# TensorE issue order in the opening phase: the two index-key units and the first key/value/index-query unit split into high products first, low products after

A Trainium2 kernel in raw Bass, reviewed for correctness before it was run.

## The reference

~~~python
import jax, jax.numpy as jnp
from jax import lax
import numpy as np
D_MODEL = 1024
BATCH = 1
SEQ = 256
DEPTH = 2
HEAD_DIM = 64
A_HEADS = 8
A_KV_HEADS = 2
A_WIDTH = A_HEADS * HEAD_DIM
A_KV_WIDTH = A_KV_HEADS * HEAD_DIM
IDX_HEADS = 4
IDX_DIM = 64
IDX_SCALE = (IDX_HEADS * IDX_DIM) ** -0.5
TOPK_MAX = 256
POOL_WINDOWS = (2, 4, 8, 16)
POOL_GROUP = 128
POOL_WIDTH = POOL_GROUP * len(POOL_WINDOWS)
EVEN_MIX_WIDTH = A_WIDTH + POOL_WIDTH
EVEN_IN_COLS = A_WIDTH + 2 * A_KV_WIDTH + IDX_HEADS * IDX_DIM + IDX_DIM + IDX_HEADS + POOL_WIDTH
C_HEADS = 16
C_WIDTH = C_HEADS * HEAD_DIM
D_FF = -(-8 * D_MODEL // (3 * 256)) * 256
N_EVEN = (DEPTH + 1) // 2
N_ODD = DEPTH // 2
Q_BLOCK = 128
EPS = 1e-6
def rms_norm(x, g):
    x32 = x.astype(jnp.float32)
    y = x32 * lax.rsqrt(jnp.mean(x32 * x32, axis=-1, keepdims=True) + EPS)
    return (y * g.astype(jnp.float32)).astype(x.dtype)
def to_blocks(a):
    b, t = a.shape[:2]
    a = a.reshape((b, t // Q_BLOCK, Q_BLOCK) + a.shape[2:])
    return jnp.moveaxis(a, 1, 0)
def from_blocks(a):
    a = jnp.moveaxis(a, 0, 1)
    return a.reshape((a.shape[0], a.shape[1] * a.shape[2]) + a.shape[3:])
def dsa_attention(q, k, v, q_idx, k_idx, w_idx):
    b, t = q.shape[:2]
    n_sel = min(TOPK_MAX, t // 4)
    rep = A_HEADS // A_KV_HEADS
    key_pos = jnp.arange(t)
    gather = jax.vmap(lambda kv, ids: kv[ids])
    def block(args):
        qb, qib, wb, start = args
        q_pos = start + jnp.arange(Q_BLOCK)
        causal = key_pos[None, :] <= q_pos[:, None]
        rel = jax.nn.relu(jnp.einsum('bthd,bsd->bths', qib, k_idx).astype(jnp.float32))
        score = jnp.einsum('bths,bth->bts', rel, wb.astype(jnp.float32)) * IDX_SCALE
        score = jnp.where(causal[None], score, -jnp.inf)
        _, sel = lax.top_k(score, n_sel)
        k_sel = gather(k, sel)
        v_sel = gather(v, sel)
        valid = sel <= q_pos[None, :, None]
        qg = qb.reshape(b, Q_BLOCK, A_KV_HEADS, rep, HEAD_DIM)
        logits = jnp.einsum('btgrd,btkgd->btgrk', qg, k_sel).astype(jnp.float32) * (HEAD_DIM ** -0.5)
        logits = jnp.where(valid[:, :, None, None, :], logits, -jnp.inf)
        p = jax.nn.softmax(logits, axis=-1).astype(v.dtype)
        o = jnp.einsum('btgrk,btkgd->btgrd', p, v_sel)
        return o.reshape(b, Q_BLOCK, A_WIDTH)
    starts = jnp.arange(t // Q_BLOCK) * Q_BLOCK
    out = lax.map(block, (to_blocks(q), to_blocks(q_idx), to_blocks(w_idx), starts))
    return from_blocks(out)
def multiscale_pool(u, pool_w, pool_scale):
    b, t, _ = u.shape
    groups = u.astype(jnp.float32).reshape(b, t, len(POOL_WINDOWS), POOL_GROUP)
    c0 = jnp.pad(jnp.cumsum(groups, axis=1), ((0, 0), (1, 0), (0, 0), (0, 0)))
    pos = jnp.arange(1, t + 1, dtype=jnp.float32)
    outs = []
    for g, w in enumerate(POOL_WINDOWS):
        cg = c0[:, :, g]
        hi = cg[:, 1:]
        lo = jnp.pad(cg[:, :t + 1 - w], ((0, 0), (w - 1, 0), (0, 0)))
        count = jnp.minimum(pos, float(w))[None, :, None]
        outs.append((hi - lo) / count - groups[:, :, g])
    mixed = jnp.stack(outs, axis=2)
    y = jnp.einsum('btgc,gcd->btgd', mixed, pool_w.astype(jnp.float32))
    return (y.reshape(b, t, POOL_WIDTH) * pool_scale.astype(jnp.float32)).astype(u.dtype)
def stick_breaking_attention(q, k, v):
    b, t = q.shape[:2]
    key_pos = jnp.arange(t)
    def block(args):
        qb, start = args
        q_pos = start + jnp.arange(Q_BLOCK)
        strict = key_pos[None, :] < q_pos[:, None]
        z = jnp.einsum('bthd,bshd->bhts', qb, k).astype(jnp.float32) * (HEAD_DIM ** -0.5)
        brk = jnp.where(strict, jax.nn.softplus(z), 0.0)
        later = jnp.pad(brk[..., 1:], ((0, 0), (0, 0), (0, 0), (0, 1)))
        remain = lax.cumsum(later, axis=3, reverse=True)
        log_a = jax.nn.log_sigmoid(z) - remain
        a = jnp.where(strict, jnp.exp(log_a), 0.0).astype(v.dtype)
        o = jnp.einsum('bhts,bshd->bthd', a, v)
        return o.reshape(b, Q_BLOCK, C_WIDTH)
    starts = jnp.arange(t // Q_BLOCK) * Q_BLOCK
    out = lax.map(block, (to_blocks(q), starts))
    return from_blocks(out)
def even_mixer(h, w_in, w_out, q_g, k_g, pool_w, pool_scale):
    b, t, _ = h.shape
    proj = h @ w_in
    sizes = [A_WIDTH, A_KV_WIDTH, A_KV_WIDTH, IDX_HEADS * IDX_DIM, IDX_DIM, IDX_HEADS]
    offsets = np.cumsum(sizes).tolist()
    q, k, v, qi, ki, wi, u = jnp.split(proj, offsets, axis=-1)
    q = rms_norm(q.reshape(b, t, A_HEADS, HEAD_DIM), q_g)
    k = rms_norm(k.reshape(b, t, A_KV_HEADS, HEAD_DIM), k_g)
    v = v.reshape(b, t, A_KV_HEADS, HEAD_DIM)
    attn = dsa_attention(q, k, v, qi.reshape(b, t, IDX_HEADS, IDX_DIM), ki, wi)
    pooled = multiscale_pool(u, pool_w, pool_scale)
    return jnp.concatenate([attn, pooled], axis=-1) @ w_out
def odd_mixer(h, w_qkv, w_out):
    b, t, _ = h.shape
    q, k, v = jnp.split((h @ w_qkv).reshape(b, t, 3, C_HEADS, HEAD_DIM), 3, axis=2)
    o = stick_breaking_attention(q[:, :, 0], k[:, :, 0], v[:, :, 0])
    return o @ w_out
def swiglu(h, w1, w3, w2):
    return (jax.nn.silu(h @ w1) * (h @ w3)) @ w2
def first_inputs(seed: int = 0) -> dict:
    key = jax.random.key(seed)
    ks = jax.random.split(key, 16)
    f32 = jnp.float32
    def dense(k, shape):
        return jax.random.normal(k, shape, f32) * (shape[-2] ** -0.5)
    def gain(k, shape, s):
        return 1.0 + s * jax.random.normal(k, shape, f32)
    return {
        'x': jax.random.normal(ks[0], (BATCH, SEQ, D_MODEL), f32),
        'norm_mix_g': gain(ks[1], (DEPTH, D_MODEL), 0.05),
        'norm_ffn_g': gain(ks[2], (DEPTH, D_MODEL), 0.05),
        'ev_w_in': dense(ks[3], (N_EVEN, D_MODEL, EVEN_IN_COLS)),
        'ev_w_out': dense(ks[4], (N_EVEN, EVEN_MIX_WIDTH, D_MODEL)),
        'ev_q_norm_g': gain(ks[5], (N_EVEN, HEAD_DIM), 0.05),
        'ev_k_norm_g': gain(ks[6], (N_EVEN, HEAD_DIM), 0.05),
        'ev_pool_w': dense(ks[7], (N_EVEN, len(POOL_WINDOWS), POOL_GROUP, POOL_GROUP)),
        'ev_pool_scale': gain(ks[8], (N_EVEN, POOL_WIDTH), 0.1),
        'od_w_qkv': dense(ks[9], (N_ODD, D_MODEL, 3 * C_WIDTH)),
        'od_w_out': dense(ks[10], (N_ODD, C_WIDTH, D_MODEL)),
        'ffn_w1': dense(ks[11], (DEPTH, D_MODEL, D_FF)),
        'ffn_w3': dense(ks[12], (DEPTH, D_MODEL, D_FF)),
        'ffn_w2': dense(ks[13], (DEPTH, D_FF, D_MODEL)),
    }
def first_block(x, norm_mix_g, norm_ffn_g, ev_w_in, ev_w_out, ev_q_norm_g, ev_k_norm_g,
              ev_pool_w, ev_pool_scale, od_w_qkv, od_w_out, ffn_w1, ffn_w3, ffn_w2):
    for layer in range(DEPTH):
        i = layer // 2
        h = rms_norm(x, norm_mix_g[layer])
        if layer % 2 == 0:
            x = x + even_mixer(h, ev_w_in[i], ev_w_out[i], ev_q_norm_g[i], ev_k_norm_g[i],
                               ev_pool_w[i], ev_pool_scale[i])
        else:
            x = x + odd_mixer(h, od_w_qkv[i], od_w_out[i])
        h = rms_norm(x, norm_ffn_g[layer])
        x = x + swiglu(h, ffn_w1[layer], ffn_w3[layer], ffn_w2[layer])
    return x
DEPTH_2 = 1
RET_HEADS = 4
RET_DK = 128
RET_DV = 256
RET_CHUNK = 128
ROPE_BASE = 10000.0
MOBA_HEADS = 8
MOBA_DH = 64
MOBA_BLOCK = 256
MOBA_TOPK = 3
MOBA_QBLOCK = 64
FFN_HIDDEN = ((8 * D_MODEL + 3 * 256 - 1) // (3 * 256)) * 256
RET_QK = RET_HEADS * RET_DK
RET_V = RET_HEADS * RET_DV
MOBA_W = MOBA_HEADS * MOBA_DH
IN_SPLITS = (RET_QK, RET_QK, RET_V, RET_V, MOBA_W, MOBA_W, MOBA_W, D_MODEL, D_MODEL)
IN_COLS = sum(IN_SPLITS)
RMS_EPS = 1e-6
GN_EPS = 1e-5
NEG = -1e30
def rmsnorm(x, w):
    xf = x.astype(jnp.float32)
    y = xf * lax.rsqrt(jnp.mean(xf * xf, axis=-1, keepdims=True) + RMS_EPS)
    return (y * w.astype(jnp.float32)).astype(x.dtype)
def rotary(x, pos):
    half = x.shape[-1] // 2
    inv = ROPE_BASE ** (-jnp.arange(half, dtype=jnp.float32) / half)
    ang = pos.astype(jnp.float32)[:, None] * inv[None, :]
    cos = jnp.cos(ang)[None, :, None, :].astype(x.dtype)
    sin = jnp.sin(ang)[None, :, None, :].astype(x.dtype)
    x1, x2 = x[..., :half], x[..., half:]
    return jnp.concatenate([x1 * cos - x2 * sin, x2 * cos + x1 * sin], axis=-1)
def retention(q, k, v):
    B, S, H, _ = q.shape
    dv = v.shape[-1]
    C = RET_CHUNK
    NC = S // C
    dt = q.dtype
    def chunks(t):
        return t.reshape(B, NC, C, H, t.shape[-1]).transpose(0, 3, 1, 2, 4)
    qc, kc, vc = chunks(q), chunks(k), chunks(v)
    lg = jnp.log1p(-jnp.exp2(-5.0 - jnp.arange(H, dtype=jnp.float32)))
    idx = jnp.arange(C, dtype=jnp.float32)
    diff = idx[:, None] - idx[None, :]
    dmat = jnp.where(diff >= 0, jnp.exp(jnp.maximum(diff, 0.0)[None] * lg[:, None, None]), 0.0).astype(dt)
    xi = jnp.exp((idx + 1.0)[None, :] * lg[:, None]).astype(dt)
    zeta = jnp.exp((C - 1.0 - idx)[None, :] * lg[:, None]).astype(dt)
    g_chunk = jnp.exp(C * lg).astype(dt)
    scores = jnp.einsum('bhcnd,bhcmd->bhcnm', qc, kc) * dmat[None, :, None]
    o_inner = jnp.einsum('bhcnm,bhcme->bhcne', scores, vc)
    upd = jnp.einsum('bhcmd,bhcme->bhcde', kc * zeta[None, :, None, :, None], vc)
    upd = jnp.moveaxis(upd, 2, 0)
    def step(state, u):
        return g_chunk[None, :, None, None] * state + u, state
    _, r_prev = lax.scan(step, jnp.zeros_like(upd[0]), upd)
    r_prev = jnp.moveaxis(r_prev, 0, 2)
    o_cross = jnp.einsum('bhcnd,bhcde->bhcne', qc * xi[None, :, None, :, None], r_prev)
    o = (o_inner + o_cross).transpose(0, 2, 3, 1, 4).reshape(B, S, H, dv)
    of = o.astype(jnp.float32)
    mu = jnp.mean(of, axis=-1, keepdims=True)
    var = jnp.mean(jnp.square(of - mu), axis=-1, keepdims=True)
    o = ((of - mu) * lax.rsqrt(var + GN_EPS)).astype(dt)
    return o.reshape(B, S, H * dv)
def gather_blocks(blocks, sel):
    return jax.vmap(jax.vmap(lambda bl, ix: bl[ix]))(blocks, sel)
def moba_attention(q, k, v):
    B, S, H, dh = q.shape
    BLK, QB = MOBA_BLOCK, MOBA_QBLOCK
    sp = ((S + BLK - 1) // BLK) * BLK
    pad = ((0, 0), (0, sp - S), (0, 0), (0, 0))
    qh = jnp.pad(q, pad).transpose(0, 2, 1, 3)
    kh = jnp.pad(k, pad).transpose(0, 2, 1, 3)
    vh = jnp.pad(v, pad).transpose(0, 2, 1, 3)
    nb = sp // BLK
    kb = kh.reshape(B, H, nb, BLK, dh)
    vb = vh.reshape(B, H, nb, BLK, dh)
    kbar = jnp.mean(kb, axis=3)
    topk = min(MOBA_TOPK, nb)
    scale = dh ** -0.5
    n_qb = sp // QB
    def one_block(qi):
        start = qi * QB
        blk = start // BLK
        qb = lax.dynamic_slice_in_dim(qh, start, QB, axis=2)
        gate = jnp.einsum('bhqd,bhnd->bhqn', qb, kbar).astype(jnp.float32)
        gate = jnp.where(jnp.arange(nb)[None, None, None, :] < blk, gate, NEG)
        _, sel = lax.top_k(gate, topk)
        valid = sel < blk
        ks = gather_blocks(kb, sel)
        vs = gather_blocks(vb, sel)
        s_sel = jnp.einsum('bhqd,bhqkjd->bhqkj', qb, ks).astype(jnp.float32) * scale
        s_sel = jnp.where(valid[..., None], s_sel, NEG).reshape(B, H, QB, topk * BLK)
        k_own = lax.dynamic_index_in_dim(kb, blk, axis=2, keepdims=False)
        v_own = lax.dynamic_index_in_dim(vb, blk, axis=2, keepdims=False)
        s_own = jnp.einsum('bhqd,bhjd->bhqj', qb, k_own).astype(jnp.float32) * scale
        qpos = start + jnp.arange(QB)
        kpos = blk * BLK + jnp.arange(BLK)
        s_own = jnp.where(kpos[None, :] <= qpos[:, None], s_own, NEG)
        p = jax.nn.softmax(jnp.concatenate([s_sel, s_own], axis=-1), axis=-1)
        p_sel = p[..., :topk * BLK].reshape(B, H, QB, topk, BLK).astype(v.dtype)
        p_own = p[..., topk * BLK:].astype(v.dtype)
        return (jnp.einsum('bhqkj,bhqkjd->bhqd', p_sel, vs)
                + jnp.einsum('bhqj,bhjd->bhqd', p_own, v_own))
    out = lax.map(one_block, jnp.arange(n_qb))
    out = out.transpose(1, 0, 3, 2, 4).reshape(B, sp, H * dh)
    return out[:, :S]
def second_inputs(seed: int = 0) -> dict:
    key = jax.random.key(seed)
    ks = jax.random.split(key, 12)
    def w(k, shape, fan_in):
        return jax.random.normal(k, shape, jnp.float32) * fan_in ** -0.5
    def gain(k, shape):
        return 1.0 + 0.02 * jax.random.normal(k, shape, jnp.float32)
    return {
        "x": jax.random.normal(ks[0], (BATCH, SEQ, D_MODEL), jnp.float32),
        "norm1_w": gain(ks[1], (DEPTH_2, D_MODEL)),
        "w_in": w(ks[2], (DEPTH_2, D_MODEL, IN_COLS), D_MODEL),
        "q_norm_w": gain(ks[3], (DEPTH_2, MOBA_DH)),
        "k_norm_w": gain(ks[4], (DEPTH_2, MOBA_DH)),
        "w_ret_out": w(ks[5], (DEPTH_2, RET_V, D_MODEL), RET_V),
        "w_moba_out": w(ks[6], (DEPTH_2, MOBA_W, D_MODEL), MOBA_W),
        "w_o": w(ks[7], (DEPTH_2, D_MODEL, D_MODEL), D_MODEL),
        "norm2_w": gain(ks[8], (DEPTH_2, D_MODEL)),
        "w_ffn_gate": w(ks[9], (DEPTH_2, D_MODEL, FFN_HIDDEN), D_MODEL),
        "w_ffn_up": w(ks[10], (DEPTH_2, D_MODEL, FFN_HIDDEN), D_MODEL),
        "w_ffn_down": w(ks[11], (DEPTH_2, FFN_HIDDEN, D_MODEL), FFN_HIDDEN),
    }
def second_block(x, norm1_w, w_in, q_norm_w, k_norm_w, w_ret_out, w_moba_out, w_o,
              norm2_w, w_ffn_gate, w_ffn_up, w_ffn_down):
    B, S, _ = x.shape
    pos = jnp.arange(S)
    split_points = [int(v) for v in np.cumsum(IN_SPLITS)[:-1]]
    for l in range(DEPTH_2):
        h = rmsnorm(x, norm1_w[l])
        proj = h @ w_in[l]
        rq, rk, rv, rg, mq, mk, mv, ga, gb = jnp.split(proj, split_points, axis=-1)
        rq = rotary(rq.reshape(B, S, RET_HEADS, RET_DK), pos)
        rk = rotary(rk.reshape(B, S, RET_HEADS, RET_DK), pos) * (RET_DK ** -0.5)
        rv = rv.reshape(B, S, RET_HEADS, RET_DV)
        ret = jax.nn.silu(rg) * retention(rq, rk, rv)
        a = ret @ w_ret_out[l]
        mq = rmsnorm(mq.reshape(B, S, MOBA_HEADS, MOBA_DH), q_norm_w[l])
        mk = rmsnorm(mk.reshape(B, S, MOBA_HEADS, MOBA_DH), k_norm_w[l])
        mv = mv.reshape(B, S, MOBA_HEADS, MOBA_DH)
        b = moba_attention(mq, mk, mv) @ w_moba_out[l]
        mix = jax.nn.sigmoid(ga) * a + jax.nn.sigmoid(gb) * b
        x = x + mix @ w_o[l]
        h2 = rmsnorm(x, norm2_w[l])
        f = (jax.nn.silu(h2 @ w_ffn_gate[l]) * (h2 @ w_ffn_up[l])) @ w_ffn_down[l]
        x = x + f
    return x
def setup_inputs(seed=0):
    out = dict(first_inputs(seed))
    for name, value in second_inputs(seed + 1).items():
        if name != "x":
            out[name + "_2"] = value
    return out
def reference(
    x, norm_mix_g, norm_ffn_g, ev_w_in, ev_w_out, ev_q_norm_g, ev_k_norm_g, ev_pool_w,
    ev_pool_scale, od_w_qkv, od_w_out, ffn_w1, ffn_w3, ffn_w2, norm1_w_2, w_in_2, q_norm_w_2,
    k_norm_w_2, w_ret_out_2, w_moba_out_2, w_o_2, norm2_w_2, w_ffn_gate_2, w_ffn_up_2,
    w_ffn_down_2,
):
    x = first_block(
        x, norm_mix_g, norm_ffn_g, ev_w_in, ev_w_out, ev_q_norm_g, ev_k_norm_g, ev_pool_w,
        ev_pool_scale, od_w_qkv, od_w_out, ffn_w1, ffn_w3, ffn_w2,
    )
    return second_block(
        x, norm1_w_2, w_in_2, q_norm_w_2, k_norm_w_2, w_ret_out_2, w_moba_out_2, w_o_2,
        norm2_w_2, w_ffn_gate_2, w_ffn_up_2, w_ffn_down_2,
    )
_drawn_inputs = setup_inputs
def setup_inputs(seed=0):
    import zlib
    import numpy as np
    out = dict(_drawn_inputs(seed))
    spreads = {}
    factors = {'ev_q_norm_g': 5.926,
     'ev_k_norm_g': 5.84,
     'norm1_w_2': 6.104,
     'q_norm_w_2': 8.0,
     'k_norm_w_2': 8.0,
     'norm2_w_2': 5.477}
    for name, (base, spread) in spreads.items():
        noise = np.random.default_rng([zlib.crc32(name.encode()), seed]).standard_normal(out[name].shape)
        drawn = base * np.exp(spread * noise) if base else spread * noise
        out[name] = __import__('jax').numpy.asarray(drawn.astype(out[name].dtype))
    for name, factor in factors.items():
        out[name] = (out[name] * factor).astype(out[name].dtype)
    return out
~~~

## The kernel before

This version passed the check below.

Parts that the change does not touch are left out, as marked.

~~~python
from contextlib import ExitStack
import concourse.bass as bass
from concourse import mybir
import numpy as np
F32 = mybir.dt.float32
F32R = mybir.dt.float32r
ALU = mybir.AluOpType
ACT = mybir.ActivationFunctionType
AX_X = mybir.AxisListType.X
P = 128
SEQ = 256
NT = SEQ // P
D = 1024
KD = D // P
HD = 64
FF = 2816
FC = 256
FSTEPS = FF // FC
EPS = 1e-6
GN_EPS = 1e-5
N_SEL = 64
IDX_HEADS = 4
IDX_SCALE = (IDX_HEADS * HD) ** -0.5
QK_SCALE = HD ** -0.5
RET_HEADS = 4
RET_DV = 256
RET_SCALE = 128 ** -0.5
MASKED = -(2.0 ** 100)
TAKEN = -(2.0 ** 127)
TRI = P + SEQ
UNIT = 2048
RING = 3
SETS = SET_A, SET_B, SET_C = (0, 1), (2, 3), (4, 5)
TALL_MID = (2, 3, 4, 5)
TALL_ENDS, TALL_SPLIT = (6, 7, 0, 1), (0, 1, 4, 5)
XT_BANKS = ((6, 7), (2, 3))
E_LB, M_LB = (0, 1), ((4, 5), (6, 7))
KW_BANK, KW_T_BANK = 4, 5
PT_BANK = 6
PAIRS = FIRST_PAIR, SECOND_PAIR, THIRD_PAIR, LAST_PAIR = (2, 4, 7, 9)
PLAIN = (0, 1, 6)
DVE_SUMS = (1, 2, 4)
# ... lines 43 to 54 left out
FFN_ORDER = ffn_order()
FFN_UNITS = len(FFN_ORDER)
FFN_AT = {name: i for i, name in enumerate(FFN_ORDER)}
DOWNS = [name[1] for name in FFN_ORDER if name[0] == "D"]
DOWN_SEQ = {c: i for i, c in enumerate(DOWNS)}
CONST_COLS = {}
# ... lines 61 to 65 left out
CONST_N = _at
# ... lines 67 to 97 left out
def program(nc, x, norm_mix_g, norm_ffn_g, ev_w_in, ev_w_out, ev_q_norm_g, ev_k_norm_g, ev_pool_w,
# ... lines 99 to 118 left out
    KI_COLS = HD + IDX_HEADS
    ki, kvqi = (wide_src(w0, 1024, KI_COLS, k0) for k0 in (0, 4)), (wide_src(w0, 512, 512, k0) for k0 in (0, 4))
    FIRST_KVQI, U_KVQI = 1, 2
    units += [src for both in zip(ki, kvqi) for src in both]
    U_POOL = add_wide(w0, 1024 + KI_COLS)
    U_Q = add_wide(w0, 0)
    U_EOUT = add_tall(ev_w_out[0], (2, 3, 0, 1))
    U_FFN = [add_ffn()]
    U_QKV = [add_wide(od_w_qkv[0], 1024 * part + 512 * half)
             for part, half in ((0, 0), (1, 0), (0, 1), (1, 1), (2, 0), (2, 1))]
    U_OOUT = add_tall(od_w_out[0], range(4))
# ... lines 130 to 133 left out
    PAIR_ORDER = (1, 5, 6, 2, 3, 7, 4)
# ... lines 135 to 145 left out
    U_GA = {i: U_P2[P2_PAIR] + m for m, i in enumerate(PAIR_ORDER)}
    GA_COLS = P2_COLS[P2_PAIR], P2_COLS[P2_PAIR + 1]
    U_MOBA = add_tall(w_moba_out_2[0], range(2))
    U_RET = add_tall(w_ret_out_2[0], range(4))
    U_WO = add_tall(w_o_2[0], range(4))
    U_FFN.append(add_ffn())
    N_UNITS = len(units)
# ... lines 153 to 157 left out
    RING_UNITS = [n for n in range(N_UNITS) if in_ring(n)]
    RING_AT = {n: m for m, n in enumerate(RING_UNITS)}
    FFN_W = [(ffn_w1[0], ffn_w3[0], ffn_w2[0]), (ffn_w1[1], ffn_w3[1], ffn_w2[1]),
             (w_ffn_gate_2[0], w_ffn_up_2[0], w_ffn_down_2[0])]
    NORM_G = [norm_mix_g[0], norm_ffn_g[0], norm_mix_g[1], norm_ffn_g[1], norm1_w_2[0], None, norm2_w_2[0]]
    NORMS = [k for k in range(7) if NORM_G[k] is not None]
    FFN_NORM = (1, 3, 6)
    with ExitStack() as ctx:
        def sb(name, shape, dt=F32):
            return ctx.enter_context(nc.sbuf_tensor(name, shape, dt))
        def sem(name):
            return ctx.enter_context(nc.semaphore(name))
# ... lines 170 to 182 left out
        DECAY_AT = CONST_COLS["decay"][0]
# ... lines 184 to 188 left out
        psum = ctx.enter_context(nc.psum_tensor("psum", [P, 8, 512], F32))
# ... lines 190 to 217 left out
        FIRST_XT_BANKS = (4, 0, 1, 5, 6, 7, 2, 3)
        FIRST_GAIN_BANK = FIRST_XT_BANKS[KD - 1]
        junk = arena[:, 13 * 1024:14 * 1024]
        TALLS = {u: i + 1 for i, u in enumerate((U_EOUT, U_FFN[0], U_OOUT, U_FFN[1], U_MOBA, U_RET, U_WO, U_FFN[2]))}
# ... lines 222 to 242 left out
        SOFTMAX_END = take.at
# ... lines 244 to 270 left out
        A_RING = 4
# ... lines 272 to 369 left out
        FIRST_ORDER = ((0, 0), (1, 0), (0, 1), (1, 1))
        def first_xT_out(kk):
            return bank(FIRST_XT_BANKS[kk], 0, SEQ)
        HALVED = (FIRST_KVQI, U_KVQI + 1)
# ... lines 374 to 377 left out
        QKV_READS = [(qkv_copied, 2), (qk_scaled, 2), (qk_scaled, 4), (qk_scaled, 6), (v_copied, 2), (v_copied, 4)]
# ... lines 379 to 383 left out
        GA_BANKS = GA_C11, GA_C12, GA_C2 = 2, 3, 0
# ... lines 385 to 398 left out
        def step_done(eng, f, c, t):
            if t:
                eng.wait_ge(unit_used, U_FFN[f] + FFN_AT["U", c, 1] + 1)
            else:
                ss = step_set(c)
                before = sum(1 for u, s, _ in wide_chunks if s == ss and u < U_FFN[f])
                eng.wait_ge(wide_ready[ss], before + ((len(PLAIN) - 1) * f + PLAIN.index(c) if c else f + 1))
        def step_set(c):
            return 0 if c else 2
# ... lines 408 to 432 left out
        Q_T_BEFORE, Q_T_BANK, RBC_BANK = 3, 4, 6
        SCALED_AT = {4: (0, 1), 6: (1, 0), 8: (1, 1)}
        Z_BEFORE = {6 + p: (p, p + 1) for p in range(0, 8, 2)}
        WEIGHTS_AT = {6 + p: p for p in range(8)}
        A_T_BEFORE = {7 + p: p for p in range(8)}
        PV_MID = {10: (0, 1), 11: (2, 3), 12: (4, 5), 14: (6, 7)}
        A_T_BANK = 6
        MOBA_L = {6: (0, 1), 11: (2, 3)}
        MOBA_SOFT = {6: 0, 7: 1, 11: 2, 12: 3}
        MOBA_T = {7: 0, 9: 1, 12: 2, 14: 3}
        MOBA_PV = {10: (0, 1), 15: (2, 3)}
# ... lines 444 to 447 left out
        ROUNDS = N_SEL // 8
        TOPK_SCORED = IDX_HEADS + 2 * ROUNDS + 1 + IDX_HEADS
        block = ctx.enter_context(nc.Block())
        @block.sync
        def _(sp):
            def ring_slot_free(n):
                m = RING_AT[n]
                if m >= RING:
                    sp.wait_ge(low_ready, RING_UNITS[m - RING] + 1)
                return m % RING
            def load(n):
# ... lines 459 to 477 left out
            def load_ffn(f):
                n0 = U_FFN[f]
                p = FIRST_PAIR
                def low_is_made(*unit):
                    sp.wait_ge(low_ready, n0 + FFN_AT[unit] + 1)
                def load_x11(p):
                    low_is_made("P", pair_before(p), 5)
# ... lines 485 to 497 left out
                load_up(f, 1, 0)
                sp.wait_ge(low_ready, ARENA_FREE[f])
                up_quarter(f, X11, p, 0, x11_in)
                up_quarter(f, b12_block(p), p + 1, 0, x12_in)
# ... lines 502 to 529 left out
            ARENA_FREE = (U_EOUT + 5, U_FFN[1] + 1, U_WO + 3)
# ... lines 531 to 569 left out
        def _(pool):
# ... lines 571 to 601 left out
            def split_low(n):
                pool.wait_ge(high_ready, n + 1)
                pool.wait_ge(low_ready, n)
                nc.gpsimd.tensor_tensor(low[:, n % RING, :], raw[:, n % RING, :], high[:, n % RING, :].bitcast(F32), ALU.subtract
                                        ).then_inc(low_ready, 1)
            def weight_sums(f):
                for p in PAIRS:
# ... lines 609 to 649 left out
        def _(act):
            def split_high(n):
# ... lines 652 to 656 left out
                if n >= RING:
                    act.wait_ge(unit_used, n - RING + 1)
                nc.scalar.activation(high[:, n % RING, 0:cols], raw[:, r, 0:cols], ACT.Copy).then_inc(high_ready, 1)
            def block_high(n, src):
                act.wait_ge(unit_used, n - RING + 1)
                nc.scalar.activation(high[:, n % RING, :], src, ACT.Copy).then_inc(high_ready, 1)
            def split_high_halves(n):
                i, r = HALVED.index(n), n % RING
                act.wait_ge(first_half_in[i], 16)
                if n >= RING:
                    act.wait_ge(unit_used, n - RING + 1)
                nc.scalar.activation(high[:, r, 0:UNIT // 2], raw[:, r, 0:UNIT // 2], ACT.Copy).then_inc(first_half_high, 1)
                act.wait_ge(landed[r], 32 * (n // RING + 1) - 16)
                nc.scalar.activation(high[:, r, UNIT // 2:], raw[:, r, UNIT // 2:], ACT.Copy).then_inc(high_ready, 1)
            def x_high(k, e, dst=xh, amid={}):
                for t in range(NT):
                    for q in range(2):
# ... lines 674 to 734 left out
            def ffn(f):
# ... lines 736 to 743 left out
                def hiddenT(c):
                    s = DOWN_SEQ[c]
                    act.wait_ge(hiddenT_ready, down_seq(f, c) + 1)
                    if s >= 2:
                        act.wait_ge(unit_used, n0 + FFN_AT["D", DOWNS[s - 2]] + 1)
                    nc.scalar.activation(gh[:, s % 2], bank(6).rearrange("p (k n) -> p k n", k=2), ACT.Copy).then_inc(gh_ready, 1)
                def up(c, second):
# ... lines 751 to 753 left out
                def pair_product_done(p, i):
                    act.wait_ge(unit_used, n0 + FFN_AT["P", p, i] + 1)
                def high_b11(p):
                    act.wait_ge(x11_in, 32 * pair_seq(f, p) + 32)
# ... lines 758 to 797 left out
                up(1, 1)
                act.wait_ge(rstd_ready, 2 * NORMS.index(FFN_NORM[f]) + 2)
                gated(0, 1)
                gated(0, 0)
# ... lines 802 to 888 left out
            act.dma_start(ident, consts[:, 0:P]).then_inc(ident_in, 16)
            act.dma_start(gains[0:KD, 0:P], NORM_G[0].rearrange("(k p) -> k p", k=KD)).then_inc(first_gain_in, 16)
            def first_x_high(kk):
                act.wait_ge(first_xT, kk + 1)
                nc.scalar.activation(xh[:, kk, :], first_xT_out(kk), ACT.Copy, scale=first_gain[:, kk:kk + 1]
                                     ).then_inc(first_high, 1)
            first_x_high(0)
            first_x_high(1)
# ... lines 897 to 908 left out
            for t in range(NT):
                row_squares(0, 0, t)
            act.wait_ge(unit_used, 3)
            nc.scalar.activation(e_kw, psum[0:KI_COLS, KW_BANK, 0:SEQ], ACT.Copy).then_inc(kw_copied, 1)
            split_high(4)
            act.wait_ge(rstd_ready, 2)
# ... lines 915 to 1029 left out
            def ga_done(i):
                act.wait_ge(unit_used, U_GA[i] + 1)
            def ga_gate(t, half, src, scale):
                nc.scalar.activation(gate_a[:, t, half * 512:(half + 1) * 512], src, ACT.Sigmoid, scale=scale).then_inc(gates_ready, 1)
            r0, r1 = x_rstd(4, 0), x_rstd(4, 1)
            for j in range(2 * len(U_P2)):
                c, last = divmod(j, 2)
                if j == 18:
                    ga_done(1)
                    act.wait_ge(low_ready, U_GA[5] + 1)
                    nc.scalar.activation(ga_s1, bank(GA_C11), ACT.Copy, scale=x_ratio).then_inc(s1_ready, 1)
                    split_high(U_GA[2])
# ... lines 1042 to 1051 left out
                if j == 20:
                    act.wait_ge(ga_t_ready, 3)
                    block_high(U_GA[4], GA_XT2)
                    ga_done(2)
                    act.wait_ge(low_ready, U_GA[7] + 1)
                    ga_gate(0, 0, bank(GA_C11), r0)
                    act.wait_ge(c12_ready, gate_pairs_done(0))
# ... lines 1059 to 1136 left out
        def _(dve):
            def split_low(n):
                if n >= N_UNITS:
                    return
                cols = sum(s.shape[0] // P * c for _, c, s in units[n]) if units[n] else UNIT
                dve.wait_ge(high_ready, n + 1)
                nc.vector.tensor_tensor(low[:, n % RING, 0:cols], raw[:, RING_AT[n] % RING, 0:cols],
                                        high[:, n % RING, 0:cols].bitcast(F32), ALU.subtract).then_inc(low_ready, 1)
            def block_low(n, src):
                dve.wait_ge(high_ready, n + 1)
                nc.vector.tensor_tensor(low[:, n % RING, :], src, high[:, n % RING, :].bitcast(F32), ALU.subtract
                                        ).then_inc(low_ready, 1)
            def split_low_halves(n):
                i, r = HALVED.index(n), n % RING
                dve.wait_ge(first_half_high, i + 1)
                nc.vector.tensor_tensor(low[:, r, 0:UNIT // 2], raw[:, r, 0:UNIT // 2], high[:, r, 0:UNIT // 2].bitcast(F32),
                                        ALU.subtract).then_inc(first_half_low, 1)
                dve.wait_ge(high_ready, n + 1)
                nc.vector.tensor_tensor(low[:, r, UNIT // 2:], raw[:, r, UNIT // 2:], high[:, r, UNIT // 2:].bitcast(F32),
                                        ALU.subtract).then_inc(low_ready, 1)
            def split_low_quarter(n, i):
                dve.wait_ge(high_ready, n + 1)
                c = slice(i * UNIT // 4, (i + 1) * UNIT // 4)
                ins = nc.vector.tensor_tensor(low[:, n % RING, c], raw[:, RING_AT[n] % RING, c], high[:, n % RING, c].bitcast(F32),
                                              ALU.subtract)
                if i == 3:
                    ins.then_inc(low_ready, 1)
            def half(h):
                return slice(h * 512, (h + 1) * 512)
            def x_low(k, t, q, hi=xh, lo=xl):
                dve.wait_ge(xh_ready, nth(k, t, q))
                s = (slice(None), slice(4 * q, 4 * q + 4), slice(t * P, (t + 1) * P))
                nc.vector.tensor_tensor(lo[s], bank(XT_BANKS[t][q]).rearrange("p (k n) -> p k n", k=4),
                                        hi[s].bitcast(F32), ALU.subtract).then_inc(xl_ready, 1)
            def x_parts(k, add, scale, hi=xh, lo=xl, amid={}):
                for h in range(2):
                    add(0, h)
# ... lines 1174 to 1183 left out
            def tall_done(unit, end, t, h):
                if t and h:
                    dve.wait_ge(unit_used, end)
                else:
                    dve.wait_ge(tall_part, 3 * (TALLS[unit] - 1) + 2 * t + h + 1)
            def residual(unit, end, banks):
                def add(t, h):
                    tall_done(unit, end, t, h)
# ... lines 1192 to 1194 left out
            def gained(k, e):
                def scale(t, h):
                    dve.wait_ge(x_added, 4 * (e - 1) + 2 * t + h + 1)
                    dve.wait_ge(gains_in, 16 * e)
                    nc.vector.tensor_tensor(xn[:, t, half(h)], xs[:, t, half(h)], gains[:, half(h)], ALU.mult).then_inc(xn_ready, 1)
                return scale
            def head_sums(events, heads):
# ... lines 1202 to 1246 left out
            def ffn(f):
                n0 = U_FFN[f]
                r0, r1 = x_rstd(FFN_NORM[f], 0), x_rstd(FFN_NORM[f], 1)
                def gated(c, t):
                    dve.wait_ge(silu_ready, 2 * plain_seq(f, c) + t + 1)
                    if c:
                        dve.wait_ge(hiddenT_ready, down_seq(f, PLAIN[PLAIN.index(c) - 1]) + 1)
                    nc.vector.scalar_tensor_tensor(out=f_hidden[:, t, :], in0=bank(SETS[step_set(c)][t], FC, 2 * FC),
                                                   scalar=x_rstd(FFN_NORM[f], t), in1=f_silu[:, t, :],
# ... lines 1256 to 1268 left out
                def pair_product_done(p, i):
                    dve.wait_ge(unit_used, n0 + FFN_AT["P", p, i] + 1)
                def low_done(p, i):
                    dve.wait_ge(low_ready, n0 + FFN_AT["P", p, i] + 1)
                def t1(p):
                    dve.wait_ge(x11_in, 32 * pair_seq(f, p) + 32)
# ... lines 1275 to 1325 left out
                def sums_lows():
                    dve.wait_ge(sums_high, f + 1)
                    nc.vector.tensor_tensor(ml[:], f_x, mh[:].bitcast(F32), ALU.subtract).then_inc(sums_low, 1)
                dve.wait_ge(rstd_ready, 2 * NORMS.index(FFN_NORM[f]) + 2)
                nc.vector.memset(f_ones, 1.0).then_inc(prep_step, 1)
                nc.vector.reciprocal(x_inv, r1).then_inc(prep_step, 1)
# ... lines 1332 to 1437 left out
                return residual(n0, n0 + FFN_UNITS, TALL_MID)
            def first_x_low(kk):
                dve.wait_ge(first_high, kk + 1)
                nc.vector.scalar_tensor_tensor(out=xl[:, kk, :], in0=first_xT_out(kk), scalar=first_gain[:, kk:kk + 1],
                                               in1=xh[:, kk, :].bitcast(F32), op0=ALU.mult, op1=ALU.subtract
                                               ).then_inc(first_low, 1)
            dve.wait_ge(first_gain_T, 1)
            nc.vector.tensor_copy(first_gain[:], bank(FIRST_GAIN_BANK, 0, KD)).then_inc(first_gain_ready, 1)
            dve.wait_ge(first_gain_ready, 1)
            first_x_low(0)
# ... lines 1448 to 1520 left out
            query_scale(1)
            dve.wait_ge(low_ready, U_EOUT + 1)
            split_low(U_EOUT + 1)
            pair_max(0, 0, E_LB)
# ... lines 1525 to 1573 left out
            for t in range(NT):
                nc.vector.tensor_scalar(o_diag[:, t, :], ident, x_rstd(2, t), None, ALU.mult).then_inc(rdiag_ready, 1)
            def qk_scale(half, f):
                unit = U_QKV[2 * half + f]
                dst = (o_qT, o_kT)[f][:, half].rearrange("p (m j) t -> p m j t", m=2)
# ... lines 1579 to 1629 left out
            def ga_done(i):
                dve.wait_ge(unit_used, U_GA[i] + 1)
            def retention_stats():
                for t in range(NT):
# ... lines 1634 to 1640 left out
            for j in range(2 * len(U_P2)):
                c, last = divmod(j, 2)
                if j == 18:
                    b21 = ga_raw(2)
                    dve.wait_ge(low_ready, U_GA[6] + 1)
                    nc.vector.tensor_tensor(GA_XT2, b21, GA_XT2, ALU.subtract).then_inc(ga_t_ready, 1)
                    split_low(U_GA[2])
# ... lines 1648 to 1739 left out
            for t in range(NT):
                for q in range(2):
                    dve.wait_ge(ret_high, 2 * t + q + 1)
                    s = (slice(None), slice(4 * q, 4 * q + 4), slice(t * P, (t + 1) * P))
                    nc.vector.tensor_tensor(xl[s], bank(2 + 2 * t + q).rearrange("p (k n) -> p k n", k=4),
                                            xh[s].bitcast(F32), ALU.subtract).then_inc(ret_low, 1)
            split_low(U_MOBA + 3)
            split_low(U_MOBA + 4)
# ... lines 1748 to 1775 left out
        def _(pe):
            def three_products(out, n, k, cols, sh, sl, c0, c1, start, stop):
                wh, wl = slot_tile(high, n, k, cols)[:, c0:c1], slot_tile(low, n, k, cols)[:, c0:c1]
                nc.tensor.matmul(out, sh, wh, start=start, stop=False, skip_group_check=True)
                nc.tensor.matmul(out, sh, wl, start=False, stop=False, skip_group_check=True)
                return nc.tensor.matmul(out, sl, wh, start=False, stop=stop, skip_group_check=True)
            def with_high(out, n, k, cols, sh, sl, c0, c1, start):
                wh = slot_tile(high, n, k, cols)[:, c0:c1]
                nc.tensor.matmul(out, sh, wh, start=start, stop=False, skip_group_check=True)
                nc.tensor.matmul(out, sl, wh, start=False, stop=False, skip_group_check=True)
            def with_low(out, n, k, cols, sh, c0, c1, stop):
                return nc.tensor.matmul(out, sh, slot_tile(low, n, k, cols)[:, c0:c1], start=False, stop=stop, skip_group_check=True)
            def wait_x(k, t, q):
                pe.wait_ge(xl_ready, nth_low(k, t, q))
            def wide_unit(n, second, banks, cols, done, xk=None, mid=None, free=(), bank_free=None):
                halved = n in HALVED
                def x_tile(kk, t):
                    return slice(None), kk, slice(t * P, (t + 1) * P)
                def high_products(t):
                    for q, v in free:
                        pe.wait_ge(q, v - 1 + t)
                    if bank_free is not None:
                        pe.wait_ge(*bank_free[t])
                    if xk is not None:
                        wait_x(xk, t, second)
                    if t == 0:
                        if halved:
                            pe.wait_ge(first_half_high, HALVED.index(n) + 1)
                        else:
                            pe.wait_ge(high_ready, n + 1)
                    for k in range(4):
                        kk = 4 * second + k
                        if halved and t == 0 and k == 2:
                            pe.wait_ge(high_ready, n + 1)
                        s = x_tile(kk, t)
                        with_high(bank(banks[t], 0, cols), n, k, cols, xh[s], xl[s], 0, cols, kk == 0)
                    if mid and t == 0:
                        mid()
                def low_products(t):
                    if t == 0:
                        if halved:
                            pe.wait_ge(first_half_low, HALVED.index(n) + 1)
                        else:
                            pe.wait_ge(low_ready, n + 1)
                    for k in range(4):
                        kk = 4 * second + k
                        if halved and t == 0 and k == 2:
                            pe.wait_ge(low_ready, n + 1)
                        ins = with_low(bank(banks[t], 0, cols), n, k, cols, xh[x_tile(kk, t)], 0, cols, kk == KD - 1)
                    if second and t == 0:
                        ins.then_inc(done, 1)
                    return ins
                high_products(0)
                if second:
                    low_products(0)
                    high_products(1)
                else:
                    high_products(1)
                    low_products(0)
                low_products(1).then_inc(unit_used, 1)
            def wide(unit, second, cols=512, xk=None, mid=None):
                s = chunk_set(unit)
                wide_unit(FIRST_KVQI if unit + second == U_KVQI else unit + second, second, SETS[s], cols, wide_ready[s], xk=xk, mid=mid,
                          free=() if second else reads_before(unit))
            def tall_quarter(n, k0, t, k, start):
                s = (slice(None), k0 + k, slice(t * P, (t + 1) * P))
                for h in range(2):
                    ins = three_products(bank(TALL_MID[2 * t + h]), n, k, D, mh[s], ml[s], h * 512, (h + 1) * 512, start and k == 0, False)
                return ins
            def tall_unit(n, sh, sl, k0, banks, start, stop, mid=None, xk=None, late=None):
                if not stop:
                    order = [(t, k, h) for t in range(NT) for k in range(2) for h in range(2)]
                    pe.wait_ge(high_ready, n + 1)
                    for t, k, h in order:
                        if xk is not None and (k, h) == (0, 0):
                            wait_x(xk, t, k0 // 4)
                        s = (slice(None), k0 + k, slice(t * P, (t + 1) * P))
                        with_high(bank(banks[2 * t + h]), n, k, D, sh[s], sl[s], h * 512, (h + 1) * 512, start and k == 0)
                        if mid and (t, k, h) == (0, 1, 1):
                            mid()
                    pe.wait_ge(low_ready, n + 1)
                    for t, k, h in order:
                        s = (slice(None), k0 + k, slice(t * P, (t + 1) * P))
                        ins = with_low(bank(banks[2 * t + h]), n, k, D, sh[s], h * 512, (h + 1) * 512, False)
                    ins.then_inc(unit_used, 1)
                    return
                pe.wait_ge(low_ready, n + 1)
                order = [(k, h) for h in range(2) for k in range(2)]
                for t in range(NT):
                    if xk is not None:
                        wait_x(xk, t, k0 // 4)
                    for k, h in order:
                        s = (slice(None), k0 + k, slice(t * P, (t + 1) * P))
                        ins = three_products(bank(banks[2 * t + h]), n, k, D, sh[s], sl[s], h * 512, (h + 1) * 512,
                                             start and k == 0, k == 1)
                        if k == 1 and (t, h) != (1, 1):
                            ins.then_inc(tall_part, 1)
                            if late and (t, h) == (1, 0):
                                late()
                    if mid and t == 0:
                        mid()
                ins.then_inc(unit_used, 1)
            def transposes(dst_bank, srcs, done):
                for j, src in enumerate(srcs):
# ... lines 1880 to 1885 left out
            XT_LATE, XT_BEFORE, XT_MID = ((0, 0), (0, 1)), ((1, 0),), ((1, 1),)
# ... lines 1887 to 1912 left out
            def ffn(f, xk, late=None):
# ... lines 1914 to 1929 left out
                def product(p, i, out, tile, start, stop):
                    n = n0 + FFN_AT["P", p, i]
                    pe.wait_ge(high_ready, n + 1)
                    for k in range(4):
                        with_high(out, n, k, 512, *tile(k), 0, 512, start and k == 0)
                    pe.wait_ge(low_ready, n + 1)
                    for k in range(4):
                        ins = with_low(out, n, k, 512, tile(k)[0], 0, 512, stop and k == 3)
                    ins.then_inc(unit_used, 1)
                def x_tile(t, q):
                    def tile(k):
                        s = (slice(None), 4 * q + k, slice(t * P, (t + 1) * P))
# ... lines 1942 to 2008 left out
                    products_6_2_3(p)
                    product_7(p)
                    down(6)
                    product_4(p)
                    hiddenT(p + 1)
                def last_pair(p):
                    product_1(p)
                    down(8)
                    hiddenT(7)
                    product_5(p)
                    products_6_2_3(p)
                    product_7(p)
                    down(7)
                    hiddenT(p + 1)
                    product_4(p)
                    down(p + 1, mid=lambda: hiddenT(p))
                    down(p, late=late)
                xT(xk, XT_BEFORE)
                wide_unit(n0, 0, SET_C, 512, wide_ready[2], xk=xk, mid=lambda: xT(xk, XT_MID))
                wide_unit(n0 + 1, 1, SET_C, 512, wide_ready[2], xk=xk)
                x_row_scales()
                wide_unit(n0 + 2, 0, SET_A, 512, wide_ready[0])
                hiddenT(0)
                wide_unit(n0 + 3, 1, SET_A, 512, wide_ready[0])
                down(0)
                first_pair(FIRST_PAIR)
                second_pair(SECOND_PAIR)
                third_pair(THIRD_PAIR)
                last_pair(LAST_PAIR)
            def first_x_T(t, q):
                pe.wait_ge(x_in[t][q], 16)
                if (t, q) == FIRST_ORDER[1]:
                    pe.wait_ge(first_gain_ready, 1)
                for j in range(4):
                    kk = 4 * q + j
                    ins = nc.tensor.transpose(first_xT_out(kk)[:, t * P:(t + 1) * P], xs[:, t, kk * P:(kk + 1) * P], ident)
                    if t:
                        ins.then_inc(first_xT, 1)
            pe.wait_ge(ident_in, 16)
            pe.wait_ge(first_gain_in, 16)
            nc.tensor.transpose(bank(FIRST_GAIN_BANK, 0, KD), gains[0:KD, 0:P], ident[0:KD, 0:KD]).then_inc(first_gain_T, 1)
            for t, q in FIRST_ORDER:
                first_x_T(t, q)
            def index_unit(second):
                n = 2 * second
                pe.wait_ge(low_ready, n + 1)
                dst = psum[0:KI_COLS, KW_BANK, 0:SEQ]
                for k in range(4):
                    kk = 4 * second + k
                    wh, wl = slot_tile(high, n, k, KI_COLS), slot_tile(low, n, k, KI_COLS)
                    pe.wait_ge(first_low, kk + 1)
                    nc.tensor.matmul(dst, wh, xh[:, kk, :], start=kk == 0, stop=False, skip_group_check=True)
                    nc.tensor.matmul(dst, wl, xh[:, kk, :], start=False, stop=False, skip_group_check=True)
                    ins = nc.tensor.matmul(dst, wh, xl[:, kk, :], start=False, stop=kk == KD - 1, skip_group_check=True)
                ins.then_inc(unit_used, 1)
            def index_kw():
                pe.wait_ge(kw_copied, 1)
                for t in range(NT):
                    ins = nc.tensor.transpose(bank(KW_T_BANK, t * P, t * P + KI_COLS), e_kw[:, t * P:(t + 1) * P],
                                              ident[0:KI_COLS, 0:KI_COLS])
                ins.then_inc(kw_ready, 1)
            index_unit(0)
            wide(U_KVQI, 0)
            index_unit(1)
            wide(U_KVQI, 1, mid=index_kw)
            def index_T():
                pe.wait_ge(ki_copied, 2)
                pe.wait_ge(idx_w_copied, 2)
                transposes(4, [e_kk[:, t, :] for t in range(NT)], kiT_ready)
                pe.wait_ge(vqi_copied, 2)
                transposes(5, [e_vqi[:, t, P + j * P:P + (j + 1) * P] for j in range(2) for t in range(NT)], qiT_ready)
            def index_scores():
                pe.wait_ge(kiT_copied, 1)
                pe.wait_ge(qiT_copied, 1)
                for t in range(NT):
                    k = (t + 1) * P
                    for h in range(IDX_HEADS):
                        rows = slice((h % 2) * HD, (h % 2 + 1) * HD)
                        ins = nc.tensor.matmul(bank(4 + 2 * t + h % 2, (h // 2) * k, (h // 2 + 1) * k),
                                               e_qiT[rows, h // 2, t * P:(t + 1) * P], e_kiT[rows, 0:k], start=True, stop=True,
                                               skip_group_check=True)
                    ins.then_inc(idx_ready, 1)
            def pooling():
                pe.wait_ge(u_copied, 2)
                pe.wait_ge(rel_ready, 1)
                pe.wait_ge(bands_in, 16)
                for g in range(4):
                    dst = bank(4 + g // 2, (g % 2) * SEQ, (g % 2 + 1) * SEQ)
                    c = slice(g * P, (g + 1) * P)
                    nc.tensor.matmul(dst, e_u[:, 0, c], bands[:, g, 0:SEQ], start=True, stop=False, skip_group_check=True)
                    ins = nc.tensor.matmul(dst[:, P:SEQ], e_u[:, 1, c], bands[:, g, SEQ:TRI], start=False, stop=True,
                                           skip_group_check=True)
                ins.then_inc(pooled_ready, 1)
            def pool_mix():
                pe.wait_ge(pooled_copied, 1)
                pe.wait_ge(headT_copied, 1)
                pe.wait_ge(poolw_scaled, 1)
                for g in range(4):
                    ins = nc.tensor.matmul(bank(6 + g // 2, (g % 2) * SEQ, (g % 2 + 1) * SEQ), poolw[:, g, :], e_pm[:, g, :],
# ... lines 2108 to 2135 left out
            pe.wait_ge(poolmix_low, 1)
            pe.wait_ge(low_ready, E0 + 1)
            tall_quarter(E0, 4, 0, 0, True)
            tall_quarter(E0, 4, 0, 1, True)
            tall_quarter(E0, 4, 1, 0, True)
            even_qT()
            tall_quarter(E0, 4, 1, 1, True).then_inc(unit_used, 1)
            pe.wait_ge(masks_ready, 1)
            pe.wait_ge(headT_copied, 3)
            pe.wait_ge(sel_ready, 2)
            even_logits(0)
            pe.wait_ge(low_ready, E1 + 1)
            tall_quarter(E1, 6, 0, 0, False)
            tall_quarter(E1, 6, 0, 1, False)
# ... lines 2150 to 2154 left out
            softmax_T(0, 1)
            tall_quarter(E1, 6, 1, 1, False).then_inc(unit_used, 1)
            even_pv(1)
            even_logits(3)
            softmax_T(0, 2)
            pe.wait_ge(low_ready, E2 + 1)
            tall_quarter(E2, 0, 0, 0, False)
            even_pv(2)
# ... lines 2163 to 2165 left out
            even_pv(3)
            tall_quarter(E2, 0, 1, 1, False).then_inc(unit_used, 1)
            pe.wait_ge(pv_low, 4)
            tall_unit(E3, mh, ml, 2, TALL_MID, False, True, late=lambda: xT(1, XT_LATE))
# ... lines 2170 to 2181 left out
            def turned_unit(unit, second, mid):
                n, s = unit + second, chunk_set(unit)
                free = () if second else reads_before(unit)
                def out(m, b):
                    return bank(SETS[s][m], b * SEQ, (b + 1) * SEQ)
                def cols(m, b):
                    return slice((2 * m + b) * P, (2 * m + b + 1) * P)
                def high_products(m):
                    for q, v in free:
                        pe.wait_ge(q, v - 1 + m)
                    if m == 0:
                        pe.wait_ge(high_ready, n + 1)
                    for k in range(4):
                        kk = 4 * second + k
# ... lines 2196 to 2199 left out
                    if m == 0:
                        mid()
                def low_products(m):
                    if m == 0:
                        pe.wait_ge(low_ready, n + 1)
                    for k in range(4):
                        kk = 4 * second + k
# ... lines 2207 to 2216 left out
                else:
                    high_products(1)
                    low_products(0)
                low_products(1).then_inc(unit_used, 1)
            def stick_z(p):
                half, j = divmod(p, 4)
# ... lines 2223 to 2253 left out
            def stick_pv(p, u):
# ... lines 2255 to 2258 left out
                if p == 7:
                    pe.wait_ge(beta_ready, 8)
                pe.wait_ge(v_copied, 2 * half + 2)
                for e in range(2):
                    a = o_aT[:, p % A_RING, e, :]
# ... lines 2264 to 2302 left out
            def ga_product(i, out, sh, sl, start, stop):
                n = U_GA[i]
                pe.wait_ge(high_ready, n + 1)
                for k in range(4):
                    with_high(bank(out), n, k, 512, sh[:, k, :], sl[:, k, :], 0, 512, start and k == 0)
                pe.wait_ge(low_ready, n + 1)
                for k in range(4):
                    ins = with_low(bank(out), n, k, 512, sh[:, k, :], 0, 512, stop and k == 3)
                ins.then_inc(unit_used, 1)
            def ga_x(t, q):
                s = (slice(None), slice(4 * q, 4 * q + 4), slice(t * P, (t + 1) * P))
# ... lines 2314 to 2339 left out
            GA_FREED = ((gates_ready, 1), (c12_ready, gate_pairs_done(0))), ((gates_ready, 4), (rg_ready, 4))
# ... lines 2341 to 2413 left out
_INS = ['x', 'norm_mix_g', 'norm_ffn_g', 'ev_w_in', 'ev_w_out', 'ev_q_norm_g', 'ev_k_norm_g', 'ev_pool_w',
# ... lines 2415 to 2417 left out
def kernel(**inputs):
# ... lines 2419 to 2422 left out
    for name in _INS:
        a = np.ascontiguousarray(inputs[name])
        arrays[f"in_{name}"] = a
        args.append(nc.dram_tensor(f"in_{name}", a.shape, mybir.dt.from_np(a.dtype), kind="ExternalInput").ap())
    arrays["consts"] = constants()
    args.append(nc.dram_tensor("consts", (P, CONST_N), F32, kind="ExternalInput").ap())
    args.append(nc.dram_tensor("out", (1, SEQ, D), F32, kind="ExternalOutput").ap())
# ... lines 2430 to 2433 left out
~~~

## The change

The change lets TensorE start earlier in the opening phase. In `index_unit`, the products of high weights with high x need only `high_ready` and `first_high`, so they are issued before the low parts of weights and x exist; the two correction products follow once `low_ready` and `first_low` arrive. In `wide_unit`, the first key/value/index-query unit runs the first half of its high weights for both row tiles, then the second half, and only then the low products. The sums are the same, taken in another order.

~~~diff
--- before.py
+++ after.py
@@ -1824,8 +1824,20 @@
                         ins = with_low(bank(banks[t], 0, cols), n, k, cols, xh[x_tile(kk, t)], 0, cols, kk == KD - 1)
                     if second and t == 0:
                         ins.then_inc(done, 1)
                     return ins
+                def first_unit_high():
+                    for half in range(2):
+                        pe.wait_ge(*((high_ready, n + 1) if half else (first_half_high, HALVED.index(n) + 1)))
+                        for t in range(2):
+                            for k in (2 * half, 2 * half + 1):
+                                s = x_tile(k, t)
+                                with_high(bank(banks[t], 0, cols), n, k, cols, xh[s], xl[s], 0, cols, k == 0)
+                if n == FIRST_KVQI:
+                    first_unit_high()
+                    low_products(0)
+                    low_products(1).then_inc(unit_used, 1)
+                    return
                 high_products(0)
                 if second:
                     low_products(0)
                     high_products(1)
@@ -2050,17 +2062,21 @@
             for t, q in FIRST_ORDER:
                 first_x_T(t, q)
             def index_unit(second):
                 n = 2 * second
-                pe.wait_ge(low_ready, n + 1)
                 dst = psum[0:KI_COLS, KW_BANK, 0:SEQ]
+                pe.wait_ge(high_ready, n + 1)
                 for k in range(4):
                     kk = 4 * second + k
-                    wh, wl = slot_tile(high, n, k, KI_COLS), slot_tile(low, n, k, KI_COLS)
+                    pe.wait_ge(first_high, kk + 1)
+                    nc.tensor.matmul(dst, slot_tile(high, n, k, KI_COLS), xh[:, kk, :], start=kk == 0, stop=False, skip_group_check=True)
+                pe.wait_ge(low_ready, n + 1)
+                for k in range(4):
+                    kk = 4 * second + k
+                    nc.tensor.matmul(dst, slot_tile(low, n, k, KI_COLS), xh[:, kk, :], start=False, stop=False, skip_group_check=True)
                     pe.wait_ge(first_low, kk + 1)
-                    nc.tensor.matmul(dst, wh, xh[:, kk, :], start=kk == 0, stop=False, skip_group_check=True)
-                    nc.tensor.matmul(dst, wl, xh[:, kk, :], start=False, stop=False, skip_group_check=True)
-                    ins = nc.tensor.matmul(dst, wh, xl[:, kk, :], start=False, stop=kk == KD - 1, skip_group_check=True)
+                    ins = nc.tensor.matmul(dst, slot_tile(high, n, k, KI_COLS), xl[:, kk, :], start=False, stop=kk == KD - 1,
+                                           skip_group_check=True)
                 ins.then_inc(unit_used, 1)
             def index_kw():
                 pe.wait_ge(kw_copied, 1)
                 for t in range(NT):
~~~

## The check

The check is the build for the chip, then a run in the instruction-level simulator with its race detector on. The run must end, and the outputs must be finite and agree with the reference within bounds. The ways it can end:

A. it passes
B. a data race: two accesses to the same memory (SBUF, PSUM or DRAM) that nothing orders, a PSUM bank conflict among them
C. a semaphore race: a wait that different increments can meet, or an increment or clear that is not ordered with a wait and can change what the wait sees
D. deadlock or hang: instructions wait on each other for ever, whether the build finds the cycle, the simulator stops, or the run times out
E. NaN or inf turns up in an output or on the way
F. wrong values: finite, but they differ from the reference by more than the check allows
G. a read of memory that was never written or still holds another tile's data, or an access out of bounds
H. the build refuses the kernel: no space, an operand or instruction that the hardware rules do not allow, or a check of the builder such as low-precision accumulation
I. the chip stops the program with an error

## The review, before the run

**Bank 4, `index_unit(0)`: the place that deserves the least trust.**
- `FIRST_XT_BANKS = (4, 0, 1, 5, 6, 7, 2, 3)` puts transposed x tile kk = 0 in bank 4, columns 0 to 255. `KW_BANK` is also 4, and `dst = psum[0:KI_COLS, KW_BANK, 0:SEQ]` covers partitions 0 to 67 of those same columns. The first matmul of `index_unit(0)`, with `start=kk == 0`, therefore overwrites x tile 0.
- That tile has two readers. ACT's `first_x_high(0)` reads it and increments `first_high`. DVE's `first_x_low(0)` reads `in0=first_xT_out(kk)` after `dve.wait_ge(first_high, kk + 1)` and increments `first_low`.
- Before the change, PE passed `low_ready >= 1` and `first_low >= 1` ahead of the first matmul. The `first_low` wait was also the guard that DVE had finished reading bank 4.
- Now the first matmul follows only `high_ready >= 1` and `first_high >= 1`, both raised by ACT. `first_high = 1` is the same event that releases the DVE read, so PE and DVE are siblings after it.
- `split_high(0)` has no `unit_used` wait because 0 < `RING`. In the shown ACT code, nothing between `first_x_high(0)` and `high_ready = 1` depends on DVE having read the tile.
- `first_gain_ready` does not help: DVE raises it before `first_x_low(0)`. The `first_low` wait in the second loop comes after five matmuls have written the bank.
- By time, DVE probably finishes first, since ACT still has `first_x_high(1)` and a weight split to do. That is luck, not order. A detector that follows semaphores sees a PE write and a DVE read of the same bytes with no edge. The Trainium skill's PSUM page also makes a TensorE write and a VectorE read meeting in one bank and quadrant a collision.

**Other x tiles.** Tiles 1, 2 and 3 lie in banks 0, 1 and 5. `index_unit(0)` still ends having waited `first_low >= 4`, so tiles 0 to 3 are fully read before the next unit. If U_KVQI takes set A (0, 1), its banks are free. `index_unit(1)` adds to bank 4 with `start=False`, long after tile 0's readers, and is safe.

**`first_unit_high`.**
- n = 1 has `second = 0`, so kk = k. Halves (0, 1) and (2, 3) match the two 1024-column halves of a 4 × 512 unit.
- `first_half_high >= 1` and then `high_ready >= 2` cover the weights. `xh` and `xl` for kk 0 to 3 are covered by `first_low >= 4`.
- Each of the two banks gets `start` exactly once, at k = 0. A low product never precedes its bank's start.
- The path skips the `free` waits. This is the first wide unit, so `reads_before` should be empty; its body is not shown. `xk`, `mid` and `bank_free` are None in this call.

**Counts.** `unit_used` still rises once per unit, in the order 0, 1, 2, 3. `done` is not raised for `second = 0`, as before. ACT's `unit_used >= 3` still means `index_unit(1)` has completed.

**Deadlock.** Every new wait was implied by an older, stronger one: `first_low` implies `first_high`, and `low_ready` implies `high_ready`. No new cycle appears.

**Semaphore races.** `first_high` gains a second waiter, but ACT remains the only engine shown incrementing it.

**Numerics, shapes, writes.** The three products per k are the same, summed in fp32 in another order. `stop` falls on the last matmul of kk = 7. Operands, dtypes and slices are unchanged. Ordinary matmul rules hold, so a build refusal is unlikely.

**Wrong values.** If PE did overtake DVE, `xl[:, 0, :]` would be computed from partial index sums. The missing order should be reported before any value comparison.

Chances: A 0.08, B 0.85, C 0.02, D 0.01, E 0.005, F 0.02, G 0.005, H 0.005, I 0.005.

Forecast: B

## The result

The version failed with a data race.

~~~text
PsumBankConflict: PSUM bank conflict (core 0): PE WRITE(psum) and the earlier DVE READ(psum) both use PSUM bank 4, partitions 0-31, and nothing orders them: the earlier instruction is DVE instruction #2 and engine PE is only synchronized with DVE instructions through #1. Two engines may not access one 2048-byte PSUM bank within the same 32-partition quadrant at the same time, reads included and whether or not their bytes overlap (here partitions 0-127 on DVE and 0-67 on PE): the bank is one single-ported RAM per partition and the hardware does not arbitrate. On trn2 the NEFF runs to completion and NRT reports TRAINIUM_NC_ERROR_TYPE_PSUM_COLLISION (NRT_EXEC_COMPLETED_WITH_ERR, code 1004), a colliding read can return corrupted data and a colliding Activation or DVE write is mostly dropped; measured for every pairing of a PE write, an Activation read or write and a DVE read or write in one block, clean across quadrants and across banks. Order the two with a semaphore wait, or put them on different banks. (neuron-cc's scheduler fences such pairs, in a pass concourse does not run; Tile serializes the accesses to each PSUM bank.)
Prior Instruction I-2122 : DVE TensorScalarPtr wait:S[first_high]>=1 out=[dt.float32r@xl_set:[[2048, 128], [1, 256]]] in=[dt.float32@psum_set+2048:[[4096, 128], [1, 256]], dt.float32@first_gain_set:[[8, 128], [1, 1]], dt.float32@xh_set:[[2048, 128], [1, 256]]] op0=AluOpType.mult reverse0=False op1=AluOpType.subtract reverse1=False apply_transpose=False is_tensor_scalar_addr=False is_scalar_tensor_tensor=True is_tensor_tensor_scan=False negate_second_output=False  update:S[first_low]++1
Current Instruction I-3846 :  PE Matmult wait:S[first_high]>=1 out=[dt.float32@psum_set+2048:[[4096, 68], [1, 256]]] in=[dt.float32r@xh_set:[[2048, 128], [1, 256]], dt.float32r@high_set:[[6144, 128], [1, 68]]] start_tensor_calc=True stop_tensor_calc=False tile_size=(128, 128) tile_position=(0, 0) 
~~~

## The repair

A later version passed the same check. Against the failing version:

~~~diff
--- before.py
+++ after.py
@@ -2059,18 +2059,20 @@
             pe.wait_ge(ident_in, 16)
             pe.wait_ge(first_gain_in, 16)
             nc.tensor.transpose(bank(FIRST_GAIN_BANK, 0, KD), gains[0:KD, 0:P], ident[0:KD, 0:KD]).then_inc(first_gain_T, 1)
             for t, q in FIRST_ORDER:
                 first_x_T(t, q)
             def index_unit(second):
                 n = 2 * second
                 dst = psum[0:KI_COLS, KW_BANK, 0:SEQ]
                 pe.wait_ge(high_ready, n + 1)
+                if not second:
+                    pe.wait_ge(first_low, 1)
                 for k in range(4):
                     kk = 4 * second + k
                     pe.wait_ge(first_high, kk + 1)
                     nc.tensor.matmul(dst, slot_tile(high, n, k, KI_COLS), xh[:, kk, :], start=kk == 0, stop=False, skip_group_check=True)
                 pe.wait_ge(low_ready, n + 1)
                 for k in range(4):
                     kk = 4 * second + k
                     nc.tensor.matmul(dst, slot_tile(low, n, k, KI_COLS), xh[:, kk, :], start=False, stop=False, skip_group_check=True)
                     pe.wait_ge(first_low, kk + 1)
~~~

## Why

The fault is a removed guard on PSUM bank 4. That bank serves two purposes in the opening phase.

- `FIRST_XT_BANKS = (4, 0, 1, 5, 6, 7, 2, 3)` puts transposed x tile 0 in bank 4, columns 0 to 255.
- `KW_BANK` is also 4, so `dst = psum[0:KI_COLS, KW_BANK, 0:SEQ]` uses the same 256 columns on partitions 0 to 67 (`KI_COLS` = 64 + 4). The tool prints both operands at `psum_set+2048`, which is element 4 × 512.

Tile 0 has two readers. ACT reads it in `first_x_high(0)` and raises `first_high`. DVE reads it in `first_x_low(0)`, which starts after `dve.wait_ge(first_high, kk + 1)` and raises `first_low`.

Before the change, TensorE passed `pe.wait_ge(first_low, kk + 1)` with kk = 0 ahead of its first index matmul into bank 4. That wait supplied the low x operand. It also told TensorE that DVE had finished with the bank.

The change put the high × high products in a loop of their own, guarded by `pe.wait_ge(high_ready, n + 1)` and `pe.wait_ge(first_high, kk + 1)`. The high x operand really is ready at that point, but no wait shows that the destination is free. `first_high >= 1` is the same event that releases the DVE read, so the read and the PE write become siblings. The `first_low` wait now comes after four high matmuls and one low-weight matmul have been issued into the bank.

The message shows this directly. Both instructions carry `wait:S[first_high]>=1`. The DVE instruction is the `scalar_tensor_tensor` with `update:S[first_low]++1`, numbered #2. In DVE's printed order the copy into `first_gain` comes just before it, which fits #1. That copy raises `first_gain_ready`, which TensorE waits for in `first_x_T`, so PE is "only synchronized with DVE instructions through #1".

The repair adds `if not second:` and `pe.wait_ge(first_low, 1)` before the first loop. The first increment of `first_low` in the printed DVE order is that of `first_x_low(0)`, so the wait gives a real edge from the DVE read to the first PE write. This cures the fault rather than silencing the checker.

`index_unit(1)` needs no such wait. `index_unit(0)` has already waited for `first_low >= 4`, and tile 0's read is long past. The repair is only these two lines. `first_unit_high`, the reordered products and the other waits stay as they were, and the repaired version passed with them, so under this check none of them is a fault once the early wait is in place.

The wait gives back some of the early start: the first high product of unit 0 again follows DVE's work on tile 0. How much time remains won is not shown. Moving the index sums to another bank would need the same kind of care: `FIRST_XT_BANKS` names all eight banks, so each one holds an x tile in this phase. The runs also do not show whether the two accesses overlapped in simulated time. The report is about missing order, not a measured overlap.

## On a chip

Yes, if the two accesses meet in time. The Trainium skill's PSUM page says that a TensorE write and a VectorE read on one bank and quadrant raise an error and that the colliding read mostly returns wrong data. By the code, a DVE read that came after the matmul would also form partitions 0 to 67 of `xl[:, 0, :]` from partial index sums instead of x; whether timing on a chip would let either happen is not shown.

## The review in hindsight

The review was right in letter and cause. The deciding step was to ask what the old `first_low` wait did besides deliver an operand: "The `first_low` wait was also the guard that DVE had finished reading bank 4." It found this by matching `FIRST_XT_BANKS[0]` to `KW_BANK`. It then saw that `first_high = 1` releases both the DVE read and the PE write. It also checked that `first_gain_ready` comes too early to help, and the tool's "through #1" agrees.

Two points were left conditional: whether U_KVQI takes set A, and whether `reads_before` is empty for the first unit. Both depend on lines not printed. The repaired version passes with those parts untouched, so neither point is a fault under this check.

## What to carry to other kernels

When a wait is moved later so that work can start earlier, list everything the old wait ordered, including the last reads of the memory that the early work overwrites. A semaphore that says an operand is ready does not by itself say the destination bank is free. If a PSUM bank holds first one tensor and then an accumulator, check that a semaphore orders every engine's reads of the first tensor, in the quadrants the accumulator uses, before the accumulator's first matmul. A wait on the event that starts a reader is no proof that the reader has ended.
